# A change to a kernel

A Trainium2 kernel in raw Bass. Each change is traced through the code before it is run; then its result is given, and at the end why.

## The inputs

From the reference program:

~~~python
D_MODEL = 1024
BATCH = 1
SEQ = 256
DEPTH = 1
DEC_BATCH = 1
DEC_SEQ = 1024
PAST_LEN = 512
GRID_W = 64
HEAD_DIM = 64
ATTN_SCALE = HEAD_DIM ** -0.5
EPS = 1e-6
NA_HEADS = 8
NA_WIDTH = NA_HEADS * HEAD_DIM
NA_KH = 8
NA_KW = 16
NA_QCB = 16
NA_KCB = 32
NA_NCB = GRID_W // NA_QCB
WA_Q_HEADS = 8
WA_KV_HEADS = 2
WA_GROUP = WA_Q_HEADS // WA_KV_HEADS
WA_WIDTH = WA_Q_HEADS * HEAD_DIM
WA_KV_WIDTH = WA_KV_HEADS * HEAD_DIM
WINDOW = 128
WA_BLOCK = 128
ROPE_HALF = HEAD_DIM // 2
ROPE_BASE = 10000.0
IN_SPLITS = (NA_WIDTH, NA_WIDTH, NA_WIDTH, NA_WIDTH,
             WA_WIDTH, WA_KV_WIDTH, WA_KV_WIDTH, WA_WIDTH,
             D_MODEL, D_MODEL)
D_IN = 4 * NA_WIDTH + 2 * WA_WIDTH + 2 * WA_KV_WIDTH + 2 * D_MODEL
kernel_name = "hybrid_natten_swa_diffusion_step"
_drawn_inputs = setup_inputs
def setup_inputs(seed: int = 0) -> dict:
    key = jax.random.key(seed)
    ks = jax.random.split(key, 20)
    f32 = jnp.float32
    nrm = lambda k, shp, s: jax.random.normal(k, shp, f32) * s
    return {
        "x_prompt": nrm(ks[0], (BATCH, SEQ, D_MODEL), 1.0),
        "x_sample": nrm(ks[1], (DEC_BATCH, DEC_SEQ, D_MODEL), 1.0),
        "cache_a_k": nrm(ks[2], (DEC_BATCH, DEPTH, PAST_LEN, NA_HEADS, HEAD_DIM), 1.0),
        "cache_a_v": nrm(ks[3], (DEC_BATCH, DEPTH, PAST_LEN, NA_HEADS, HEAD_DIM), 1.0),
        "cache_b_k": nrm(ks[4], (DEC_BATCH, DEPTH, PAST_LEN, WA_KV_HEADS, HEAD_DIM), 1.0),
        "cache_b_v": nrm(ks[5], (DEC_BATCH, DEPTH, PAST_LEN, WA_KV_HEADS, HEAD_DIM), 1.0),
        "c": nrm(ks[6], (DEC_BATCH, D_MODEL), 1.0),
        "c_ctx": nrm(ks[7], (D_MODEL,), 1.0),
        "w_ada": nrm(ks[8], (DEPTH, D_MODEL, 3 * D_MODEL), D_MODEL ** -0.5),
        "b_ada": nrm(ks[9], (DEPTH, 3 * D_MODEL), 0.02),
        "w_in": nrm(ks[10], (DEPTH, D_MODEL, D_IN), D_MODEL ** -0.5),
        "rpb_a": nrm(ks[11], (DEPTH, NA_HEADS, 2 * NA_KH - 1, 2 * NA_KW - 1), 0.1),
        "sink_b": nrm(ks[12], (DEPTH, WA_Q_HEADS), 0.5),
        "w_br_a": nrm(ks[13], (DEPTH, NA_WIDTH, D_MODEL), NA_WIDTH ** -0.5),
        "w_br_b": nrm(ks[14], (DEPTH, WA_WIDTH, D_MODEL), WA_WIDTH ** -0.5),
        "w_out": nrm(ks[15], (DEPTH, D_MODEL, D_MODEL), D_MODEL ** -0.5),
        "final_norm_g": 1.0 + nrm(ks[16], (D_MODEL,), 0.02),
    }
def setup_inputs(seed=0):
    import zlib
    import numpy as np
    out = dict(_drawn_inputs(seed))
    spreads = {}
    factors = {'cache_a_k': 3.364,
     'cache_a_v': 3.015,
     'cache_b_k': 3.808,
     'cache_b_v': 3.406,
     'rpb_a': 64.0,
     'sink_b': 28.856,
     'final_norm_g': 8.197}
    for name, (base, spread) in spreads.items():
        noise = np.random.default_rng([zlib.crc32(name.encode()), seed]).standard_normal(out[name].shape)
        drawn = base * np.exp(spread * noise) if base else spread * noise
        out[name] = __import__('jax').numpy.asarray(drawn.astype(out[name].dtype))
    for name, factor in factors.items():
        out[name] = (out[name] * factor).astype(out[name].dtype)
    return out
~~~

## The kernel

This version passes the check below. Parts that the changes do not touch are left out, as marked.

~~~python
from contextlib import ExitStack
import numpy as np
import concourse.bass as bass
from concourse import mybir
F32 = mybir.dt.float32
F32R = mybir.dt.float32r
ALU = mybir.AluOpType
ACT = mybir.ActivationFunctionType
AX = mybir.AxisListType
P = 128
D = 1024
KD = D // P
LAT, PROMPT = 1024, 256
TOK = LAT + PROMPT
PAST = 512
HD = 64
GRID_W = 64
ROWS = LAT // GRID_W
NA_HEADS, NA_KH, NA_KW = 8, 8, 16
QR, QC = 8, 16
KR, KC = 12, 32
NCB = GRID_W // QC
KC0 = [min(max(j * QC - (KC - QC) // 2, 0), GRID_W - KC) for j in range(NCB)]
BIAS_TYPE = [0, 1, 1, 2]
TYPE_BLOCK = [0, 1, 3]
TYPE_OFF = [KC0[j] - j * QC for j in TYPE_BLOCK]
BR, BC = 16, 48
WINDOW = 128
NB = KR * KC
SW = PAST + NB
PAIRS = 4
EPS = 1e-6
QSCALE = -(HD ** -0.5)
BIG = 1e30
VH = 10
UNIT = 320
UNITS = TOK // UNIT
GROUPS = [(0, 512), (512, 512), (1024, 256)]
GATE_BLOCKS = 24
GPP = 3
STEPS = 10
CHUNKS = [1, 1] + [4] * 8
CHUNK0 = [sum(CHUNKS[:s]) for s in range(STEPS)]
NCHUNK = sum(CHUNKS)
def split_mm(eng, out, lhs, rhs, n_k, begun=None):
    for k in range(n_k):
        for i, (a, b) in enumerate(((0, 0), (0, 1), (1, 0))):
            mm = eng.matmul(out, lhs(a, k), rhs(b, k), start=(k == 0 and i == 0), stop=(k == n_k - 1 and i == 2))
            if begun is not None and k == 0 and i == 0:
                mm.then_inc(begun, 1)
    return mm
def split(eng, hi, lo, src, one, hi_sem, hi_value, lo_sem):
    eng.tensor_tensor(hi, src, one[:, :].to_broadcast(list(src.shape)), ALU.mult).then_inc(hi_sem, 1)
    eng.wait_ge(hi_sem, hi_value)
    eng.tensor_tensor(lo, src, hi.bitcast(F32), ALU.subtract).then_inc(lo_sem, 1)
def startup(nc, io, hm, ident, wv, wkb):
    with ExitStack() as ctx:
        def sb(name, shape, dt=F32):
            return ctx.enter_context(nc.sbuf_tensor(name, shape, dt))
        def ps(name, shape):
            return ctx.enter_context(nc.psum_tensor(name, shape, F32))
        def sem(name):
            return nc.alloc_semaphore(name=name)
        XG = [(0, 4), (4, 4), (8, 2)]
# ... lines 65 to 75 left out
        ss = sb("ss", [P, 12])
        rms = sb("rms", [P, 12])
        rstd = sb("rstd", [P, 12])
        epsc = sb("epsc", [P, 1])
        one = sb("one", [P, 1])
# ... lines 81 to 83 left out
        small_in, ident_in, kraw_in, eps_set = sem("small_in"), sem("ident_in"), sem("kraw_in"), sem("eps_set")
        x_in = [sem(f"x_in{g}") for g in range(3)]
        wada_in = [sem(f"wada_in{i}") for i in range(4)]
        vraw_in = [sem(f"vraw_in{i}") for i in range(2)]
        silu_done, wada_used, mod_row, mod_t, mod_c, mod_ready = (
            sem(n) for n in ("silu_done", "wada_used", "mod_row", "mod_t", "mod_c", "mod_ready"))
        sq_done, rms_done, rstd_done, xn_done, xt_done = (
            sem(n) for n in ("sq_done", "rms_done", "rstd_done", "xn_done", "xt_done"))
        h_done, hi_done, lo_done, v_hi, v_lo, k_hi, k_lo = (
            sem(n) for n in ("h_done", "hi_done", "lo_done", "v_hi", "v_lo", "k_hi", "k_lo"))
        block = ctx.enter_context(nc.Block())
# ... lines 95 to 124 left out
        def _(pool):
            pool.memset(epsc[:, :], EPS).then_inc(eps_set, 1)
            pool.memset(one[:, :], 1.0).then_inc(eps_set, 1)
            pool.wait_ge(eps_set, 2)
            for k in range(KD):
                pool.wait_ge(vraw_in[k % 2], 16 * (k // 2 + 1))
                split(pool, wv[:, 0, k, :], wv[:, 1, k, :], vraw[:, k % 2, :], one, v_hi, k + 1, v_lo)
            pool.wait_ge(kraw_in, 16)
            split(pool, wkb[:, 0, :], wkb[:, 1, :], kraw[:, :], one, k_hi, 1, k_lo)
# ... lines 134 to 163 left out
        def _(pe):
            pe.wait_ge(silu_done, 1)
            for i in range(2 * KD):
                k, half = i // 2, i % 2
                pe.wait_ge(wada_in[i % 4], 16 * (i // 4 + 1))
                for c in range(2):
                    mm = pe.matmul(mod_ps[0:2, 2 * half + c, :], scol[:, k, :], wada[:, i % 4, c * 512:(c + 1) * 512],
                                   start=(k == 0), stop=(k == KD - 1))
                mm.then_inc(wada_used, 1)
            pe.wait_ge(ident_in, 16)
            pe.wait_ge(mod_row, 1)
            for b in range(2 * KD):
                mm = pe.transpose(mod_ps[:, 0, 2 * b:2 * b + 2], modrow[0:2, b * P:(b + 1) * P], ident[0:2, 0:2])
            mm.then_inc(mod_t, 1)
            for i, (g, k) in enumerate(chunks):
                pe.wait_ge(xn_done, XG[g][0] + XG[g][1])
                if i >= 2:
                    pe.wait_ge(h_done, i - 1)
                for t in range(XG[g][1]):
                    mm = pe.transpose(t_ps[:, i % 2, t * P:(t + 1) * P], x[:, g % 2, t, k * P:(k + 1) * P], ident[:, :])
                mm.then_inc(xt_done, 1)
# ... lines 185 to 216 left out
def values(nc, io, hm, wv, wkb):
    with ExitStack() as ctx:
        def sb(name, shape, dt=F32):
            return ctx.enter_context(nc.sbuf_tensor(name, shape, dt))
        def ps(name, shape):
            return ctx.enter_context(nc.psum_tensor(name, shape, F32))
        def sem(name):
            return nc.alloc_semaphore(name=name)
# ... lines 225 to 235 left out
        small_in, table_in, silu_done = sem("v_small_in"), sem("v_table_in"), sem("v_silu")
        wg_in = [sem(f"wg_in{i}") for i in range(2)]
        wg_used, g_row, g_out = sem("wg_used"), sem("g_row"), sem("g_out")
        mm_done, v_hi, v_lo, v_copy = sem("v_mm"), sem("v_hi2"), sem("v_lo2"), sem("v_copy")
# ... lines 240 to 243 left out
        block = ctx.enter_context(nc.Block())
        TT = TOK // P
        NU = 2 * TT
        HW = VH * HD // 2
# ... lines 248 to 305 left out
        def _(act):
            act.wait_ge(small_in, 32)
            act.activation(gsc[:, :, :], gcc[:, :, :], ACT.Silu).then_inc(silu_done, 1)
            for u in range(NU):
                t, n = u // 2, u % 2
                act.wait_ge(mm_done, u + 1)
                if t >= 2 and n == 0:
                    act.wait_ge(v_out[t % 2], 16 * (t // 2))
                if t * P >= LAT:
                    act.activation(vout[:, t - LAT // P, n * HW:(n + 1) * HW], v_ps[:, u % 4, 0:HW], ACT.Copy
                                   ).then_inc(v_copy, 1)
                act.activation(vst[:, t % 2, 5 * n:5 * n + 5, 0:HD],
                               v_ps[:, u % 4, 0:HW].rearrange("p (h c) -> p h c", c=HD), ACT.Copy).then_inc(v_hi, 1)
            for g, (t0, n) in enumerate(GROUPS):
                act.wait_ge(mm_done, NU + g + 1)
                if g == 1:
                    act.wait_ge(k_lo, 1)
                if g == 2:
                    act.wait_ge(k_lo, 2)
                act.activation((rot if g == 2 else raw)[:, 0:n], v_ps[:, (NU + g) % 4, 0:n], ACT.Copy).then_inc(k_raw, 1)
        @block.gpsimd
        def _(pool):
            pool.wait_ge(table_in, 32)
            for g, (t0, n) in enumerate(GROUPS[:2]):
                pool.wait_ge(k_swp, g + 1)
                pool.tensor_tensor(swp[:, :], swp[:, :], sin[:, t0:t0 + n], ALU.mult).then_inc(k_sin, 1)
# ... lines 332 to 360 left out
def pairs(nc, io, hm, ident, branch):
    A = branch == "a"
    with ExitStack() as ctx:
        def sb(name, shape, dt=F32):
            return ctx.enter_context(nc.sbuf_tensor(f"{name}_{branch}", shape, dt))
        def ps(name, shape):
            return ctx.enter_context(nc.psum_tensor(f"{name}_{branch}", shape, F32))
        def sem(name):
            return nc.alloc_semaphore(name=f"{name}_{branch}")
        w = sb("w", [P, 3, 2, D], F32R)
        wraw = sb("wraw", [P, D])
# ... lines 372 to 376 left out
        CH = 2 if A else 1
# ... lines 378 to 385 left out
        one, qscale = sb("one", [P, 1]), sb("qscale", [P, 1])
# ... lines 387 to 410 left out
        PROJ = 2 if A else 1
        TILES = PROJ + GPP
        SLOT = [0, 1, 2, 0, 1] if A else [0, 1, 2, 1]
        NG = PROJ * 3
# ... lines 415 to 418 left out
        w_in, q_in = sem("w_in"), sem("q_in")
        craw_in, w_hi, w_lo = sem("craw_in"), sem("w_hi"), sem("w_lo")
        w_begun, w_scaled = sem("w_begun"), sem("w_scaled")
# ... lines 422 to 429 left out
        esk_done, den_done, r_done, p_done = sem("esk_done"), sem("den_done"), sem("r_done"), sem("p_done")
# ... lines 431 to 436 left out
        nsk_done, ones_set = sem("nsk_done"), sem("ones_set")
        block = ctx.enter_context(nc.Block())
        base = 0 if A else PAIRS
        def grid(ap, r0, nr, c0, ncol):
            return ap[..., 0:LAT].rearrange("p (r c) -> p r c", c=GRID_W)[:, r0:r0 + nr, c0:c0 + ncol]
# ... lines 442 to 707 left out
                def high(s, chunks):
                    for c in chunks:
                        n = CHUNK0[s] + c
                        cols = len(chunk_blocks(s)[c]) * P
                        act.wait_ge(t_done, p * NCHUNK + n + 1)
                        if c == 0:
                            act.wait_ge(pva_done, p * STEPS + s)
                        if c == 2:
                            act.wait_ge(pvb_done, p * (STEPS - 2) + s - 2)
                        act.activation(pt[:, 0, c * 512:c * 512 + cols], t_ps[:, n % 2, 0:cols], ACT.Copy
                                       ).then_inc(hi_done, 1)
# ... lines 719 to 829 left out
                def low(s, chunks):
                    for c in chunks:
                        n = CHUNK0[s] + c
                        cols = len(chunk_blocks(s)[c]) * P
                        dve.wait_ge(hi_done, p * NCHUNK + n + 1)
                        dve.tensor_tensor(pt[:, 1, c * 512:c * 512 + cols], t_ps[:, n % 2, 0:cols],
                                          pt[:, 0, c * 512:c * 512 + cols].bitcast(F32), ALU.subtract).then_inc(lo_done, 1)
# ... lines 837 to 918 left out
def merge(nc, io, mg):
    with ExitStack() as ctx:
        def sb(name, shape, dt=F32):
            return ctx.enter_context(nc.sbuf_tensor(f"{name}_m", shape, dt))
        def sem(name):
            return nc.alloc_semaphore(name=f"{name}_m")
        og = sb("og", [P, 2, KD, TOK], F32R)
        wraw = sb("wraw", [P, 2, D])
        w = sb("w", [P, 2, 2, D], F32R)
        gt = sb("gt", [P, 2, 2, 512])
        tp = sb("tp", [P, 2, 2, 512])
        one = sb("one", [P, 1])
        ones_set = sem("ones_set")
        ya = ctx.enter_context(nc.psum_tensor("ya", [P, 4, 512], F32))
        yb = ctx.enter_context(nc.psum_tensor("yb", [P, 4, 512], F32))
        wraw_in = [sem("wraw_in0"), sem("wraw_in1")]
        gt_in = [sem("gt_in0"), sem("gt_in1")]
        w_hi, w_lo, w_begun = sem("w_hi"), sem("w_lo"), sem("w_begun")
        act_done, prod, summed, hi, lo, y_done = (sem(n) for n in ("act", "prod", "summed", "hi", "lo", "y_done"))
        block = ctx.enter_context(nc.Block())
        PIECES = [(e, t0, n) for e in range(2) for t0, n in GROUPS]
        TURNS = KD // 2
        NP = 6 * TURNS
        @block.sync
        def _(sp):
            def load_w(jj, e):
                sp.wait_ge(w_lo, jj * 2)
                sp.dma_start(wraw[:, e, :], io["w_br"][jj * 2 + e]).then_inc(wraw_in[e], 16)
            with sp.Fori(0, TURNS) as b:
                for n, (e, t0, tn) in enumerate(PIECES):
                    if n < 2:
                        sp.wait_ge(prod, b * 6)
                    else:
                        sp.wait_ge(prod, b * 6 + n - 1)
                    sp.dma_start(gt[:, n % 2, 0, 0:tn], io["o_d"][b * 2 + e, :, t0:t0 + tn]).then_inc(gt_in[n % 2], 16)
                    sp.dma_start(gt[:, n % 2, 1, 0:tn], io["gates_d"][b * 2 + e, :, t0:t0 + tn]).then_inc(gt_in[n % 2], 16)
            with sp.Fori(0, TURNS) as jj:
                for n, (e, t0, tn) in enumerate(PIECES):
                    if n % 3 == 0:
                        load_w(jj, e)
                    if n < 2:
                        sp.wait_ge(prod, NP + jj * 12)
                    else:
                        sp.wait_ge(prod, NP + jj * 12 + 2 * (n - 1))
                    for which in range(2):
                        sp.dma_start(gt[:, n % 2, which, 0:tn],
                                     io["gates_d"][jj * 2 + (8 + 8 * which + e), :, t0:t0 + tn]).then_inc(gt_in[n % 2], 16)
        @block.scalar
        def _(act):
            with act.Fori(0, TURNS) as b:
                for n, (e, t0, tn) in enumerate(PIECES):
                    act.wait_ge(gt_in[n % 2], (b * 3 + n // 2 + 1) * 32)
                    act.activation(gt[:, n % 2, 1, 0:tn], gt[:, n % 2, 1, 0:tn], ACT.Silu).then_inc(act_done, 1)
            with act.Fori(0, TURNS) as jj:
                for n, (e, t0, tn) in enumerate(PIECES):
                    act.wait_ge(gt_in[n % 2], (jj * 3 + n // 2 + 1 + NP // 2) * 32)
                    act.activation(gt[:, n % 2, :, 0:tn], gt[:, n % 2, :, 0:tn], ACT.Sigmoid).then_inc(act_done, 1)
                    act.wait_ge(summed, jj * 6 + n + 1)
                    act.activation(mg[:, 0, jj * 2 + e, t0:t0 + tn], tp[:, n % 2, 0, 0:tn], ACT.Copy).then_inc(hi, 1)
        @block.gpsimd
        def _(pool):
            pool.memset(one[:, :], 1.0).then_inc(ones_set, 1)
            pool.wait_ge(ones_set, 1)
            with pool.Fori(0, TURNS) as b:
                for n, (e, t0, tn) in enumerate(PIECES):
                    pool.wait_ge(hi, b * 6 + n + 1)
                    pool.tensor_tensor(og[:, 1, b * 2 + e, t0:t0 + tn], tp[:, n % 2, 0, 0:tn],
                                       og[:, 0, b * 2 + e, t0:t0 + tn].bitcast(F32), ALU.subtract).then_inc(lo, 1)
            with pool.Fori(0, TURNS) as jj:
                for e in range(2):
                    pool.wait_ge(wraw_in[e], (jj + 1) * 16)
                    pool.wait_ge(w_begun, jj * 2 + e)
                    split(pool, w[:, e, 0, :], w[:, e, 1, :], wraw[:, e, :], one, w_hi, jj * 2 + e + 1, w_lo)
                for n, (e, t0, tn) in enumerate(PIECES):
                    pool.wait_ge(hi, NP + jj * 6 + n + 1)
                    pool.tensor_tensor(mg[:, 1, jj * 2 + e, t0:t0 + tn], tp[:, n % 2, 0, 0:tn],
                                       mg[:, 0, jj * 2 + e, t0:t0 + tn].bitcast(F32), ALU.subtract).then_inc(lo, 1)
        @block.tensor
        def _(pe):
            pe.wait_ge(lo, NP)
            with pe.Fori(0, TURNS) as jj:
                for n, (e, t0, tn) in enumerate(PIECES):
                    if n % 3 == 0:
                        pe.wait_ge(w_lo, jj * 2 + e + 1)
                    pe.wait_ge(prod, NP + jj * 12 + (2 * (n - 3) if n > 3 else 0))
                    for br, y in ((0, ya), (1, yb)):
                        split_mm(pe, y[:, n % 4, 0:tn], lambda a, k: w[:, e, a, (4 * br + k) * P:(4 * br + k + 1) * P],
                                 lambda b, k: og[:, b, 4 * br + k, t0:t0 + tn], 4,
                                 w_begun if n % 3 == 0 and br == 0 else None).then_inc(y_done, 1)
        @block.vector
        def _(dve):
            with dve.Fori(0, TURNS) as b:
                for n, (e, t0, tn) in enumerate(PIECES):
                    dve.wait_ge(act_done, b * 6 + n + 1)
                    if n < 2:
                        dve.wait_ge(lo, b * 6)
                    else:
                        dve.wait_ge(lo, b * 6 + n - 1)
                    dve.tensor_tensor(tp[:, n % 2, 0, 0:tn], gt[:, n % 2, 0, 0:tn], gt[:, n % 2, 1, 0:tn], ALU.mult
                                      ).then_inc(prod, 1)
                    dve.wait_ge(prod, b * 6 + n + 1)
                    dve.tensor_copy(og[:, 0, b * 2 + e, t0:t0 + tn], tp[:, n % 2, 0, 0:tn]).then_inc(hi, 1)
            with dve.Fori(0, TURNS) as jj:
                for n, (e, t0, tn) in enumerate(PIECES):
                    dve.wait_ge(act_done, NP + jj * 6 + n + 1)
                    dve.wait_ge(y_done, (jj * 6 + n) * 2 + 2)
                    if n < 2:
                        dve.wait_ge(lo, NP + jj * 6)
                    else:
                        dve.wait_ge(lo, NP + jj * 6 + n - 1)
                    for br, y in ((0, ya), (1, yb)):
                        dve.tensor_tensor(tp[:, n % 2, br, 0:tn], y[:, n % 4, 0:tn], gt[:, n % 2, br, 0:tn], ALU.mult
                                          ).then_inc(prod, 1)
                    dve.wait_ge(prod, NP + (jj * 6 + n) * 2 + 2)
                    dve.tensor_tensor(tp[:, n % 2, 0, 0:tn], tp[:, n % 2, 0, 0:tn], tp[:, n % 2, 1, 0:tn], ALU.add
                                      ).then_inc(summed, 1)
def output(nc, io, mg):
    with ExitStack() as ctx:
        def sb(name, shape, dt=F32):
            return ctx.enter_context(nc.sbuf_tensor(f"{name}_o", shape, dt))
        def sem(name):
            return nc.alloc_semaphore(name=f"{name}_o")
        wraw = sb("wraw", [P, 2, D])
        w = sb("w", [P, 2, KD, D], F32R)
        x = sb("x", [P, 2, D])
        y = sb("y", [P, 2, D])
        gate = sb("gate", [P, 2 * D])
        gain = sb("gain", [P, D])
        sq = sb("sq", [P, D])
        ss, rms, rstd = sb("ss", [P, 2]), sb("rms", [P, 2]), sb("rstd", [P, 2])
        epsc = sb("eps", [P, 1])
        y_ps = ctx.enter_context(nc.psum_tensor("y_ps", [P, 4, D], F32))
        wraw_in = [sem("wraw_in0"), sem("wraw_in1")]
        x_in = [sem("x_in0"), sem("x_in1")]
        y_out = [sem("y_out0"), sem("y_out1")]
        rows_in, eps_set, w_hi, w_lo, mm_done, gated, res, sq_done, rms_done, r_done, y_done = (
            sem(n) for n in ("rows_in", "eps_set", "w_hi", "w_lo", "mm", "gated", "res", "sq", "rms", "r", "y"))
        block = ctx.enter_context(nc.Block())
        TT = TOK // P
        TURNS = TT // 2
        @block.sync
        def _(sp):
            for k in range(KD):
                if k >= 2:
                    sp.wait_ge(w_lo, k - 1)
                sp.dma_start(wraw[:, k % 2, :], io["w_out"][:, k, :]).then_inc(wraw_in[k % 2], 16)
            sp.dma_start(gate[:, :], io["gate_d"].rearrange("a b -> (a b)").rearrange("(o n) -> o n", o=1).to_broadcast([P, 2 * D])
                         ).then_inc(rows_in, 16)
            sp.dma_start(gain[:, :], io["gain"].to_broadcast([P, D])).then_inc(rows_in, 16)
            with sp.Fori(0, TURNS) as i:
                for e in range(2):
                    sp.wait_ge(res, i * 2)
                    sp.dma_start(x[:, e, :], io["x"][bass.ds(i * 256 + e * P, P), :]).then_inc(x_in[e], 16)
                for e in range(2):
                    sp.wait_ge(y_done, i * 2 + e + 1)
                    sp.dma_start(io["y"][bass.ds(i * 256 + e * P, P), :], y[:, e, :]).then_inc(y_out[e], 16)
            sp.wait_ge(y_out[0], TURNS * 16)
            sp.wait_ge(y_out[1], TURNS * 16)
        @block.gpsimd
        def _(pool):
            pool.memset(epsc[:, :], EPS).then_inc(eps_set, 1)
            with pool.Fori(0, TURNS) as i:
                for e in range(2):
                    pool.wait_ge(x_in[e], (i + 1) * 16)
                    pool.wait_ge(gated, i * 2 + e + 1)
                    pool.tensor_tensor(y[:, e, :], y[:, e, :], x[:, e, :], ALU.add).then_inc(res, 1)
        @block.tensor
        def _(pe):
            for t in range(TT):
                if t == 0:
                    pe.wait_ge(w_lo, KD)
                if t >= 4:
                    pe.wait_ge(gated, t - 3)
                for n in range(2):
                    mm = split_mm(pe, y_ps[:, t % 4, n * 512:(n + 1) * 512], lambda a, k: mg[:, a, k, t * P:(t + 1) * P],
                                  lambda b, k: w[:, b, k, n * 512:(n + 1) * 512], KD)
                mm.then_inc(mm_done, 1)
        @block.scalar
        def _(act):
            for k in range(KD):
                act.wait_ge(wraw_in[k % 2], 16 * (k // 2 + 1))
                act.activation(w[:, 0, k, :], wraw[:, k % 2, :], ACT.Copy).then_inc(w_hi, 1)
            act.wait_ge(eps_set, 1)
            with act.Fori(0, TURNS) as i:
                for e in range(2):
                    act.wait_ge(res, i * 2 + e + 1)
                    act.wait_ge(r_done, i * 2)
                    act.activation(sq[:, :], y[:, e, :], ACT.Square, accum_out=ss[:, e:e + 1]).then_inc(sq_done, 1)
                    act.wait_ge(sq_done, i * 2 + e + 1)
                    act.activation(rms[:, e:e + 1], ss[:, e:e + 1], ACT.Sqrt, bias=epsc[:, 0:1], scale=1.0 / D
                                   ).then_inc(rms_done, 1)
        @block.vector
        def _(dve):
            for k in range(KD):
                dve.wait_ge(w_hi, k + 1)
                dve.tensor_tensor(w[:, 1, k, :], wraw[:, k % 2, :], w[:, 0, k, :].bitcast(F32), ALU.subtract
                                  ).then_inc(w_lo, 1)
            dve.wait_ge(rows_in, 32)
            with dve.Fori(0, TURNS) as i:
                for e in range(2):
                    dve.wait_ge(mm_done, i * 2 + e + 1)
                    dve.wait_ge(y_out[e], i * 16)
                    dve.tensor_tensor(y[:, e, :], y_ps[:, bass.ds((i % 2) * 2 + e, 1), :].rearrange("p a b -> p (a b)"),
                                      gate[:, bass.ds((i // 4) * D, D)], ALU.mult).then_inc(gated, 1)
                for e in range(2):
                    dve.wait_ge(rms_done, i * 2 + e + 1)
                    dve.reciprocal(rstd[:, e:e + 1], rms[:, e:e + 1]).then_inc(r_done, 1)
                    dve.wait_ge(r_done, i * 2 + e + 1)
                    dve.scalar_tensor_tensor(out=y[:, e, :], in0=y[:, e, :], scalar=rstd[:, e:e + 1], in1=gain[:, :],
                                             op0=ALU.mult, op1=ALU.mult).then_inc(y_done, 1)
def build(nc, io):
    before = nc.snapshot_sems()
    with ExitStack() as ctx:
        hm = ctx.enter_context(nc.sbuf_tensor("h", [P, 2, KD, TOK], F32R))
        ident = ctx.enter_context(nc.sbuf_tensor("ident_sb", [P, P], F32))
        with ExitStack() as first:
            wv = first.enter_context(nc.sbuf_tensor("wv", [P, 2, KD, VH * HD], F32R))
            wkb = first.enter_context(nc.sbuf_tensor("wkb", [P, 2, D], F32R))
# ... lines 1137 to 1142 left out
    with ExitStack() as ctx:
        mg = ctx.enter_context(nc.sbuf_tensor("mg", [P, 2, KD, TOK], F32R))
        merge(nc, io, mg)
        output(nc, io, mg)
def constants():
# ... lines 1148 to 1163 left out
    half = HD // 2
# ... lines 1165 to 1169 left out
    c["cos"] = np.tile(np.concatenate([cos, cos], 1).reshape(HD, LAT), (2, 1))
    c["sin"] = np.tile(np.concatenate([-sin, sin], 1).reshape(HD, LAT), (2, 1))
# ... lines 1172 to 1202 left out
SCRATCH = {"v_d": [TOK, VH * 2 * HD], "kb_d": [2, 2, HD, TOK], "gates_d": [GATE_BLOCKS, P, TOK],
           "o_d": [KD, P, TOK], "gate_d": [2, D]}
OUTS = {"y": [TOK, D], "new_ak": [PAIRS, P, PROMPT], "new_av": [PROMPT, 8 * HD], "new_bk": [P, PROMPT],
        "new_bv": [PROMPT, 2 * HD]}
def kernel(**inputs):
# ... lines 1208 to 1211 left out
    io = {}
    for name, a in arrays.items():
        io[name[3:]] = nc.dram_tensor(name, list(a.shape), mybir.dt.from_np(a.dtype), kind="ExternalInput").ap()
    for name, shape in SCRATCH.items():
        io[name] = nc.dram_tensor(name, shape, F32, kind="Internal").ap()
    for name, shape in OUTS.items():
        io[name] = nc.dram_tensor(name, shape, F32, kind="ExternalOutput").ap()
# ... lines 1219 to 1226 left out
~~~

## The check

Each version is built for the chip and then run in the instruction-level simulator with its race detector on. The run must end, and the outputs must be finite and agree with the reference within bounds. A version can fail by a data race, a semaphore race, a deadlock, NaN or inf, wrong values, a read of memory that it has not written, or a refusal by the build. The simulator fills memory that was never written with NaN and refuses most reads of bytes that still belong to an earlier tile.

## Change 1, to the kernel above

~~~diff
--- before.py
+++ after.py
@@ -916,216 +916,279 @@
                     if s > 0:
                         low(s - 1, range(2, CHUNKS[s - 1]))
                 add_halves(STEPS - 1)
-def merge(nc, io, mg):
+def finish(nc, io):
     with ExitStack() as ctx:
         def sb(name, shape, dt=F32):
-            return ctx.enter_context(nc.sbuf_tensor(f"{name}_m", shape, dt))
+            return ctx.enter_context(nc.sbuf_tensor(f"{name}_f", shape, dt))
         def sem(name):
-            return nc.alloc_semaphore(name=f"{name}_m")
-        og = sb("og", [P, 2, KD, TOK], F32R)
-        wraw = sb("wraw", [P, 2, D])
-        w = sb("w", [P, 2, 2, D], F32R)
-        gt = sb("gt", [P, 2, 2, 512])
-        tp = sb("tp", [P, 2, 2, 512])
-        one = sb("one", [P, 1])
-        ones_set = sem("ones_set")
-        ya = ctx.enter_context(nc.psum_tensor("ya", [P, 4, 512], F32))
-        yb = ctx.enter_context(nc.psum_tensor("yb", [P, 4, 512], F32))
-        wraw_in = [sem("wraw_in0"), sem("wraw_in1")]
-        gt_in = [sem("gt_in0"), sem("gt_in1")]
-        w_hi, w_lo, w_begun = sem("w_hi"), sem("w_lo"), sem("w_begun")
-        act_done, prod, summed, hi, lo, y_done = (sem(n) for n in ("act", "prod", "summed", "hi", "lo", "y_done"))
+            return nc.alloc_semaphore(name=f"{name}_f")
+        CT = 256
+        CHUNKS_ = TOK // CT
+        PIECES = 4
+        GSLOTS = 4
+        wb = sb("wb", [P, 2, KD, D], F32R)
+        wo = sb("wo", [P, 2, KD, D], F32R)
+        og = sb("og", [P, 2, KD, CT], F32R)
+        oz = sb("oz", [P, 2, 2, 2, CT])
+        gt = sb("gt", [P, GSLOTS, 2, CT])
+        tp = sb("tp", [P, 2, 2, CT])
+        mg = sb("mg", [P, 2, KD, CT], F32R)
+        x, y = sb("x", [P, 2, D]), sb("y", [P, 2, D])
+        gate, gain = sb("gate", [P, D]), sb("gain", [P, D])
+        ss, rms, rstd = sb("ss", [P, 2]), sb("rms", [P, 2]), sb("rstd", [P, 2])
+        epsc = sb("eps", [P, 1])
+        b_ps = ctx.enter_context(nc.psum_tensor("b_ps", [P, 2, 2, 512], F32))
+        y_ps = ctx.enter_context(nc.psum_tensor("y_ps", [P, 2, D], F32))
+        w_in = [sem(f"w_in{s}") for s in range(4)]
+        w_hi, w_lo_dve, w_lo_pool = sem("w_hi"), sem("w_lo_dve"), sem("w_lo_pool")
+        oz_in = [sem("oz_in0"), sem("oz_in1")]
+        silu_done, og_prod, og_hi, og_lo = (sem(n) for n in ("silu", "og_prod", "og_hi", "og_lo"))
+        gt_in = [sem(f"gt_in{s}") for s in range(GSLOTS)]
+        sig_done, b_done, b_prod, summed, mg_hi, mg_lo = (
+            sem(n) for n in ("sig", "b_done", "b_prod", "summed", "mg_hi", "mg_lo"))
+        x_in, y_out = [sem("x_in0"), sem("x_in1")], [sem("y_out0"), sem("y_out1")]
+        gate_in, gain_in, eps_set = sem("gate_in"), sem("gain_in"), sem("eps_set")
+        y_mm, gated, res, sq_done, rms_done, r_done, y_done = (
+            sem(n) for n in ("y_mm", "gated", "res", "sq", "rms", "r", "y"))
         block = ctx.enter_context(nc.Block())
-        PIECES = [(e, t0, n) for e in range(2) for t0, n in GROUPS]
-        TURNS = KD // 2
-        NP = 6 * TURNS
+        WT = 2 * KD
+        DVE_TILES = [m for m in range(WT) if m < KD or m % 2 == 0]
+        POOL_TILES = [m for m in range(WT) if m not in DVE_TILES]
+        AHEAD = 3
+        EXTRA = [[3], [4], [5], [6, 8], [7, 9], [10, 11], [12, 13], [14, 15]]
+        def raw_w(m):
+            return (x, y)[m % 4 // 2][:, m % 2, :]
+        def parts(m):
+            w = wb if m < KD else wo
+            return w[:, 0, m % KD, :], w[:, 1, m % KD, :]
+        def wait_split(eng, m):
+            if m in DVE_TILES:
+                eng.wait_ge(w_lo_dve, DVE_TILES.index(m) + 1)
+            else:
+                eng.wait_ge(w_lo_pool, POOL_TILES.index(m) + 1)
+        def turns(eng, body):
+            body(0, True, False)
+            with eng.Fori(1, CHUNKS_ - 1) as i:
+                body(i, False, False)
+            body(CHUNKS_ - 1, False, True)
         @block.sync
         def _(sp):
-            def load_w(jj, e):
-                sp.wait_ge(w_lo, jj * 2)
-                sp.dma_start(wraw[:, e, :], io["w_br"][jj * 2 + e]).then_inc(wraw_in[e], 16)
-            with sp.Fori(0, TURNS) as b:
-                for n, (e, t0, tn) in enumerate(PIECES):
-                    if n < 2:
-                        sp.wait_ge(prod, b * 6)
+            def load_w(m):
+                if m >= 4:
+                    wait_split(sp, m - 4)
+                src = io["w_br"][m] if m < KD else io["w_out"][:, m - KD, :]
+                sp.dma_start(raw_w(m), src).then_inc(w_in[m % 4], 16)
+            def load_oz(i, n):
+                tok = bass.ds(i * CT, CT)
+                srcs = [io[d][2 * n:2 * n + 2, :, tok].rearrange("b p t -> p b t") for d in ("o_d", "gates_d")]
+                if not (isinstance(i, int) and i == 0 and n < 2):
+                    sp.wait_ge(og_lo, i * PIECES + n - 1)
+                for which in range(2):
+                    sp.dma_start(oz[:, n % 2, which, :, :], srcs[which]).then_inc(oz_in[n % 2], 16)
+            def load_gt(i, j):
+                src = io["gates_d"][8:24, :, bass.ds(i * CT, CT)].rearrange("(w j) p t -> j p w t", w=2)[j]
+                if not (isinstance(i, int) and i == 0 and j < GSLOTS):
+                    sp.wait_ge(b_prod, i * 2 * KD + 2 * (j - GSLOTS + 1))
+                sp.dma_start(gt[:, j % GSLOTS, :, :], src).then_inc(gt_in[j % GSLOTS], 16)
+            load_oz(0, 0)
+            load_oz(0, 1)
+            load_w(0)
+            load_w(1)
+            load_oz(0, 2)
+            load_oz(0, 3)
+            for j in range(GSLOTS):
+                load_gt(0, j)
+                load_w(j + 2)
+            def body(i, first, last):
+                for j in range(GSLOTS, KD):
+                    if first:
+                        load_w(j + 2)
+                        load_w(j + 6)
+                    load_gt(i, j)
+                if first:
+                    for m in range(KD + 6, WT):
+                        load_w(m)
+                    sp.dma_start(gain[:, :], io["gain"].to_broadcast([P, D])).then_inc(gain_in, 16)
+                if not last:
+                    load_oz(i + 1, 0)
+                    load_oz(i + 1, 1)
+                for e in range(2):
+                    src = io["x"][bass.ds(i * CT + e * P, P), :]
+                    if first:
+                        wait_split(sp, WT - 1 - e)
+                        wait_split(sp, WT - 3 - e)
                     else:
-                        sp.wait_ge(prod, b * 6 + n - 1)
-                    sp.dma_start(gt[:, n % 2, 0, 0:tn], io["o_d"][b * 2 + e, :, t0:t0 + tn]).then_inc(gt_in[n % 2], 16)
-                    sp.dma_start(gt[:, n % 2, 1, 0:tn], io["gates_d"][b * 2 + e, :, t0:t0 + tn]).then_inc(gt_in[n % 2], 16)
-            with sp.Fori(0, TURNS) as jj:
-                for n, (e, t0, tn) in enumerate(PIECES):
-                    if n % 3 == 0:
-                        load_w(jj, e)
-                    if n < 2:
-                        sp.wait_ge(prod, NP + jj * 12)
-                    else:
-                        sp.wait_ge(prod, NP + jj * 12 + 2 * (n - 1))
-                    for which in range(2):
-                        sp.dma_start(gt[:, n % 2, which, 0:tn],
-                                     io["gates_d"][jj * 2 + (8 + 8 * which + e), :, t0:t0 + tn]).then_inc(gt_in[n % 2], 16)
+                        sp.wait_ge(sq_done, i * 2 + e - 1)
+                    sp.dma_start(x[:, e, :], src).then_inc(x_in[e], 16)
+                stream = io["gate_d"][bass.ds(i // (LAT // CT), 1), :].to_broadcast([P, D])
+                if not first:
+                    sp.wait_ge(gated, i * 4)
+                sp.dma_start(gate[:, :], stream).then_inc(gate_in, 16)
+                if not last:
+                    load_oz(i + 1, 2)
+                    load_oz(i + 1, 3)
+                    for j in range(GSLOTS):
+                        load_gt(i + 1, j)
+                for e in range(2):
+                    dst = io["y"][bass.ds(i * CT + e * P, P), :]
+                    sp.wait_ge(y_done, i * 2 + e + 1)
+                    sp.dma_start(dst, y[:, e, :]).then_inc(y_out[e], 16)
+            turns(sp, body)
+            sp.wait_ge(y_out[0], CHUNKS_ * 16)
+            sp.wait_ge(y_out[1], CHUNKS_ * 16)
         @block.scalar
         def _(act):
-            with act.Fori(0, TURNS) as b:
-                for n, (e, t0, tn) in enumerate(PIECES):
-                    act.wait_ge(gt_in[n % 2], (b * 3 + n // 2 + 1) * 32)
-                    act.activation(gt[:, n % 2, 1, 0:tn], gt[:, n % 2, 1, 0:tn], ACT.Silu).then_inc(act_done, 1)
-            with act.Fori(0, TURNS) as jj:
-                for n, (e, t0, tn) in enumerate(PIECES):
-                    act.wait_ge(gt_in[n % 2], (jj * 3 + n // 2 + 1 + NP // 2) * 32)
-                    act.activation(gt[:, n % 2, :, 0:tn], gt[:, n % 2, :, 0:tn], ACT.Sigmoid).then_inc(act_done, 1)
-                    act.wait_ge(summed, jj * 6 + n + 1)
-                    act.activation(mg[:, 0, jj * 2 + e, t0:t0 + tn], tp[:, n % 2, 0, 0:tn], ACT.Copy).then_inc(hi, 1)
+            def silu(i, n):
+                act.wait_ge(oz_in[n % 2], (i * (PIECES // 2) + n // 2 + 1) * 32)
+                act.activation(oz[:, n % 2, 1, :, :], oz[:, n % 2, 1, :, :], ACT.Silu).then_inc(silu_done, 1)
+            def high(m):
+                act.wait_ge(w_in[m % 4], (m // 4 + 1) * 16)
+                act.activation(parts(m)[0], raw_w(m), ACT.Copy).then_inc(w_hi, 1)
+            def sigmoid(i, j):
+                act.wait_ge(gt_in[j % GSLOTS], (i * (KD // GSLOTS) + j // GSLOTS + 1) * 16)
+                act.activation(gt[:, j % GSLOTS, :, :], gt[:, j % GSLOTS, :, :], ACT.Sigmoid).then_inc(sig_done, 1)
+            silu(0, 0)
+            silu(0, 1)
+            high(0)
+            silu(0, 2)
+            silu(0, 3)
+            high(1)
+            high(2)
+            act.wait_ge(eps_set, 1)
+            def body(i, first, last):
+                sigmoid(i, 0)
+                for j in range(KD):
+                    if j + 1 < KD:
+                        sigmoid(i, j + 1)
+                    act.wait_ge(summed, i * KD + j + 1)
+                    act.activation(mg[:, 0, j, :], tp[:, j % 2, 0, :], ACT.Copy).then_inc(mg_hi, 1)
+                    if first:
+                        for m in EXTRA[j]:
+                            high(m)
+                if not last:
+                    for n in range(PIECES):
+                        silu(i + 1, n)
+                for e in range(2):
+                    act.wait_ge(res, i * 4 + 2 * e + 2)
+                    act.activation(x[:, e, :], y[:, e, :], ACT.Square, accum_out=ss[:, e:e + 1]).then_inc(sq_done, 1)
+                    act.wait_ge(sq_done, i * 2 + e + 1)
+                    if not first:
+                        act.wait_ge(r_done, i * 2 + e - 1)
+                    act.activation(rms[:, e:e + 1], ss[:, e:e + 1], ACT.Sqrt, bias=epsc[:, 0:1], scale=1.0 / D
+                                   ).then_inc(rms_done, 1)
+            turns(act, body)
         @block.gpsimd
         def _(pool):
-            pool.memset(one[:, :], 1.0).then_inc(ones_set, 1)
-            pool.wait_ge(ones_set, 1)
-            with pool.Fori(0, TURNS) as b:
-                for n, (e, t0, tn) in enumerate(PIECES):
-                    pool.wait_ge(hi, b * 6 + n + 1)
-                    pool.tensor_tensor(og[:, 1, b * 2 + e, t0:t0 + tn], tp[:, n % 2, 0, 0:tn],
-                                       og[:, 0, b * 2 + e, t0:t0 + tn].bitcast(F32), ALU.subtract).then_inc(lo, 1)
-            with pool.Fori(0, TURNS) as jj:
-                for e in range(2):
-                    pool.wait_ge(wraw_in[e], (jj + 1) * 16)
-                    pool.wait_ge(w_begun, jj * 2 + e)
-                    split(pool, w[:, e, 0, :], w[:, e, 1, :], wraw[:, e, :], one, w_hi, jj * 2 + e + 1, w_lo)
-                for n, (e, t0, tn) in enumerate(PIECES):
-                    pool.wait_ge(hi, NP + jj * 6 + n + 1)
-                    pool.tensor_tensor(mg[:, 1, jj * 2 + e, t0:t0 + tn], tp[:, n % 2, 0, 0:tn],
-                                       mg[:, 0, jj * 2 + e, t0:t0 + tn].bitcast(F32), ALU.subtract).then_inc(lo, 1)
+            def og_low(i, n):
+                pool.wait_ge(og_hi, i * PIECES + n + 1)
+                pool.tensor_tensor(og[:, 1, 2 * n:2 * n + 2, :], oz[:, n % 2, 0, :, :],
+                                   og[:, 0, 2 * n:2 * n + 2, :].bitcast(F32), ALU.subtract).then_inc(og_lo, 1)
+            pool.memset(epsc[:, :], EPS).then_inc(eps_set, 1)
+            for n in range(PIECES):
+                og_low(0, n)
+            def body(i, first, last):
+                for j in range(KD):
+                    pool.wait_ge(b_prod, (i * KD + j) * 2 + 2)
+                    pool.tensor_tensor(tp[:, j % 2, 0, :], tp[:, j % 2, 0, :], tp[:, j % 2, 1, :], ALU.add
+                                       ).then_inc(summed, 1)
+                    pool.wait_ge(mg_hi, i * KD + j + 1)
+                    pool.tensor_tensor(mg[:, 1, j, :], tp[:, j % 2, 0, :], mg[:, 0, j, :].bitcast(F32), ALU.subtract
+                                       ).then_inc(mg_lo, 1)
+                    if first:
+                        for m in EXTRA[j]:
+                            if m in POOL_TILES:
+                                pool.wait_ge(w_hi, m + 1)
+                                hi, lo = parts(m)
+                                pool.tensor_tensor(lo, raw_w(m), hi.bitcast(F32), ALU.subtract).then_inc(w_lo_pool, 1)
+                if not last:
+                    for n in range(PIECES):
+                        og_low(i + 1, n)
+            turns(pool, body)
         @block.tensor
         def _(pe):
-            pe.wait_ge(lo, NP)
-            with pe.Fori(0, TURNS) as jj:
-                for n, (e, t0, tn) in enumerate(PIECES):
-                    if n % 3 == 0:
-                        pe.wait_ge(w_lo, jj * 2 + e + 1)
-                    pe.wait_ge(prod, NP + jj * 12 + (2 * (n - 3) if n > 3 else 0))
-                    for br, y in ((0, ya), (1, yb)):
-                        split_mm(pe, y[:, n % 4, 0:tn], lambda a, k: w[:, e, a, (4 * br + k) * P:(4 * br + k + 1) * P],
-                                 lambda b, k: og[:, b, 4 * br + k, t0:t0 + tn], 4,
-                                 w_begun if n % 3 == 0 and br == 0 else None).then_inc(y_done, 1)
+            def body(i, first, last):
+                for j in range(KD):
+                    if first:
+                        wait_split(pe, j)
+                    for br in range(2):
+                        if j == 0:
+                            pe.wait_ge(og_lo, i * PIECES + 2 * br + 2)
+                        if not (first and j < 2):
+                            pe.wait_ge(b_prod, 2 * (i * KD + j - 2) + br + 1)
+                        split_mm(pe, b_ps[:, j % 2, br, 0:CT],
+                                 lambda a, k: wb[:, a, j, (4 * br + k) * P:(4 * br + k + 1) * P],
+                                 lambda b, k: og[:, b, 4 * br + k, :], 4).then_inc(b_done, 1)
+                for e in range(2):
+                    for n in range(2):
+                        if not first:
+                            pe.wait_ge(gated, i * 4 + 2 * e + n - 3)
+                        for k in range(KD):
+                            if e == 0 and n == 0:
+                                pe.wait_ge(mg_lo, i * KD + k + 1)
+                                if first:
+                                    wait_split(pe, KD + k)
+                            for q, (a, b) in enumerate(((0, 0), (0, 1), (1, 0))):
+                                mm = pe.matmul(y_ps[:, e, n * 512:(n + 1) * 512], mg[:, a, k, e * P:(e + 1) * P],
+                                               wo[:, b, k, n * 512:(n + 1) * 512],
+                                               start=(k == 0 and q == 0), stop=(k == KD - 1 and q == 2))
+                        mm.then_inc(y_mm, 1)
+            turns(pe, body)
         @block.vector
         def _(dve):
-            with dve.Fori(0, TURNS) as b:
-                for n, (e, t0, tn) in enumerate(PIECES):
-                    dve.wait_ge(act_done, b * 6 + n + 1)
-                    if n < 2:
-                        dve.wait_ge(lo, b * 6)
-                    else:
-                        dve.wait_ge(lo, b * 6 + n - 1)
-                    dve.tensor_tensor(tp[:, n % 2, 0, 0:tn], gt[:, n % 2, 0, 0:tn], gt[:, n % 2, 1, 0:tn], ALU.mult
-                                      ).then_inc(prod, 1)
-                    dve.wait_ge(prod, b * 6 + n + 1)
-                    dve.tensor_copy(og[:, 0, b * 2 + e, t0:t0 + tn], tp[:, n % 2, 0, 0:tn]).then_inc(hi, 1)
-            with dve.Fori(0, TURNS) as jj:
-                for n, (e, t0, tn) in enumerate(PIECES):
-                    dve.wait_ge(act_done, NP + jj * 6 + n + 1)
-                    dve.wait_ge(y_done, (jj * 6 + n) * 2 + 2)
-                    if n < 2:
-                        dve.wait_ge(lo, NP + jj * 6)
-                    else:
-                        dve.wait_ge(lo, NP + jj * 6 + n - 1)
-                    for br, y in ((0, ya), (1, yb)):
-                        dve.tensor_tensor(tp[:, n % 2, br, 0:tn], y[:, n % 4, 0:tn], gt[:, n % 2, br, 0:tn], ALU.mult
-                                          ).then_inc(prod, 1)
-                    dve.wait_ge(prod, NP + (jj * 6 + n) * 2 + 2)
-                    dve.tensor_tensor(tp[:, n % 2, 0, 0:tn], tp[:, n % 2, 0, 0:tn], tp[:, n % 2, 1, 0:tn], ALU.add
-                                      ).then_inc(summed, 1)
-def output(nc, io, mg):
-    with ExitStack() as ctx:
-        def sb(name, shape, dt=F32):
-            return ctx.enter_context(nc.sbuf_tensor(f"{name}_o", shape, dt))
-        def sem(name):
-            return nc.alloc_semaphore(name=f"{name}_o")
-        wraw = sb("wraw", [P, 2, D])
-        w = sb("w", [P, 2, KD, D], F32R)
-        x = sb("x", [P, 2, D])
-        y = sb("y", [P, 2, D])
-        gate = sb("gate", [P, 2 * D])
-        gain = sb("gain", [P, D])
-        sq = sb("sq", [P, D])
-        ss, rms, rstd = sb("ss", [P, 2]), sb("rms", [P, 2]), sb("rstd", [P, 2])
-        epsc = sb("eps", [P, 1])
-        y_ps = ctx.enter_context(nc.psum_tensor("y_ps", [P, 4, D], F32))
-        wraw_in = [sem("wraw_in0"), sem("wraw_in1")]
-        x_in = [sem("x_in0"), sem("x_in1")]
-        y_out = [sem("y_out0"), sem("y_out1")]
-        rows_in, eps_set, w_hi, w_lo, mm_done, gated, res, sq_done, rms_done, r_done, y_done = (
-            sem(n) for n in ("rows_in", "eps_set", "w_hi", "w_lo", "mm", "gated", "res", "sq", "rms", "r", "y"))
-        block = ctx.enter_context(nc.Block())
-        TT = TOK // P
-        TURNS = TT // 2
-        @block.sync
-        def _(sp):
-            for k in range(KD):
-                if k >= 2:
-                    sp.wait_ge(w_lo, k - 1)
-                sp.dma_start(wraw[:, k % 2, :], io["w_out"][:, k, :]).then_inc(wraw_in[k % 2], 16)
-            sp.dma_start(gate[:, :], io["gate_d"].rearrange("a b -> (a b)").rearrange("(o n) -> o n", o=1).to_broadcast([P, 2 * D])
-                         ).then_inc(rows_in, 16)
-            sp.dma_start(gain[:, :], io["gain"].to_broadcast([P, D])).then_inc(rows_in, 16)
-            with sp.Fori(0, TURNS) as i:
+            def gate_o(i, n):
+                dve.wait_ge(silu_done, i * PIECES + n + 1)
+                dve.tensor_tensor(oz[:, n % 2, 0, :, :], oz[:, n % 2, 0, :, :], oz[:, n % 2, 1, :, :], ALU.mult
+                                  ).then_inc(og_prod, 1)
+                dve.wait_ge(og_prod, i * PIECES + n + 1)
+                if n == 0 and not (isinstance(i, int) and i == 0):
+                    dve.wait_ge(b_done, i * 2 * KD)
+                dve.tensor_copy(og[:, 0, 2 * n:2 * n + 2, :], oz[:, n % 2, 0, :, :]).then_inc(og_hi, 1)
+            def low(m):
+                dve.wait_ge(w_hi, m + 1)
+                hi, lo = parts(m)
+                dve.tensor_tensor(lo, raw_w(m), hi.bitcast(F32), ALU.subtract).then_inc(w_lo_dve, 1)
+            gate_o(0, 0)
+            gate_o(0, 1)
+            low(0)
+            gate_o(0, 2)
+            gate_o(0, 3)
+            low(1)
+            low(2)
+            def body(i, first, last):
+                for j in range(KD):
+                    dve.wait_ge(sig_done, i * KD + j + 1)
+                    if not (first and j < 2):
+                        dve.wait_ge(mg_lo, i * KD + j - 1)
+                    for br in range(2):
+                        dve.wait_ge(b_done, (i * KD + j) * 2 + br + 1)
+                        dve.tensor_tensor(tp[:, j % 2, br, :], b_ps[:, j % 2, br, 0:CT], gt[:, j % GSLOTS, br, :], ALU.mult
+                                          ).then_inc(b_prod, 1)
+                    if first:
+                        for m in EXTRA[j]:
+                            if m in DVE_TILES:
+                                low(m)
+                if not last:
+                    for n in range(PIECES):
+                        gate_o(i + 1, n)
+                if first:
+                    dve.wait_ge(gain_in, 16)
+                dve.wait_ge(gate_in, (i + 1) * 16)
                 for e in range(2):
-                    sp.wait_ge(res, i * 2)
-                    sp.dma_start(x[:, e, :], io["x"][bass.ds(i * 256 + e * P, P), :]).then_inc(x_in[e], 16)
-                for e in range(2):
-                    sp.wait_ge(y_done, i * 2 + e + 1)
-                    sp.dma_start(io["y"][bass.ds(i * 256 + e * P, P), :], y[:, e, :]).then_inc(y_out[e], 16)
-            sp.wait_ge(y_out[0], TURNS * 16)
-            sp.wait_ge(y_out[1], TURNS * 16)
-        @block.gpsimd
-        def _(pool):
-            pool.memset(epsc[:, :], EPS).then_inc(eps_set, 1)
-            with pool.Fori(0, TURNS) as i:
-                for e in range(2):
-                    pool.wait_ge(x_in[e], (i + 1) * 16)
-                    pool.wait_ge(gated, i * 2 + e + 1)
-                    pool.tensor_tensor(y[:, e, :], y[:, e, :], x[:, e, :], ALU.add).then_inc(res, 1)
-        @block.tensor
-        def _(pe):
-            for t in range(TT):
-                if t == 0:
-                    pe.wait_ge(w_lo, KD)
-                if t >= 4:
-                    pe.wait_ge(gated, t - 3)
-                for n in range(2):
-                    mm = split_mm(pe, y_ps[:, t % 4, n * 512:(n + 1) * 512], lambda a, k: mg[:, a, k, t * P:(t + 1) * P],
-                                  lambda b, k: w[:, b, k, n * 512:(n + 1) * 512], KD)
-                mm.then_inc(mm_done, 1)
-        @block.scalar
-        def _(act):
-            for k in range(KD):
-                act.wait_ge(wraw_in[k % 2], 16 * (k // 2 + 1))
-                act.activation(w[:, 0, k, :], wraw[:, k % 2, :], ACT.Copy).then_inc(w_hi, 1)
-            act.wait_ge(eps_set, 1)
-            with act.Fori(0, TURNS) as i:
-                for e in range(2):
-                    act.wait_ge(res, i * 2 + e + 1)
-                    act.wait_ge(r_done, i * 2)
-                    act.activation(sq[:, :], y[:, e, :], ACT.Square, accum_out=ss[:, e:e + 1]).then_inc(sq_done, 1)
-                    act.wait_ge(sq_done, i * 2 + e + 1)
-                    act.activation(rms[:, e:e + 1], ss[:, e:e + 1], ACT.Sqrt, bias=epsc[:, 0:1], scale=1.0 / D
-                                   ).then_inc(rms_done, 1)
-        @block.vector
-        def _(dve):
-            for k in range(KD):
-                dve.wait_ge(w_hi, k + 1)
-                dve.tensor_tensor(w[:, 1, k, :], wraw[:, k % 2, :], w[:, 0, k, :].bitcast(F32), ALU.subtract
-                                  ).then_inc(w_lo, 1)
-            dve.wait_ge(rows_in, 32)
-            with dve.Fori(0, TURNS) as i:
-                for e in range(2):
-                    dve.wait_ge(mm_done, i * 2 + e + 1)
-                    dve.wait_ge(y_out[e], i * 16)
-                    dve.tensor_tensor(y[:, e, :], y_ps[:, bass.ds((i % 2) * 2 + e, 1), :].rearrange("p a b -> p (a b)"),
-                                      gate[:, bass.ds((i // 4) * D, D)], ALU.mult).then_inc(gated, 1)
-                for e in range(2):
+                    dve.wait_ge(x_in[e], (i + 1) * 16)
+                    if not first:
+                        dve.wait_ge(y_out[e], i * 16)
+                    for n in range(2):
+                        half = slice(n * 512, (n + 1) * 512)
+                        dve.wait_ge(y_mm, i * 4 + 2 * e + n + 1)
+                        dve.tensor_tensor(y[:, e, half], y_ps[:, e, half], gate[:, half], ALU.mult).then_inc(gated, 1)
+                        dve.wait_ge(gated, i * 4 + 2 * e + n + 1)
+                        dve.tensor_tensor(y[:, e, half], y[:, e, half], x[:, e, half], ALU.add).then_inc(res, 1)
                     dve.wait_ge(rms_done, i * 2 + e + 1)
                     dve.reciprocal(rstd[:, e:e + 1], rms[:, e:e + 1]).then_inc(r_done, 1)
                     dve.wait_ge(r_done, i * 2 + e + 1)
                     dve.scalar_tensor_tensor(out=y[:, e, :], in0=y[:, e, :], scalar=rstd[:, e:e + 1], in1=gain[:, :],
                                              op0=ALU.mult, op1=ALU.mult).then_inc(y_done, 1)
+            turns(dve, body)
 def build(nc, io):
     before = nc.snapshot_sems()
     with ExitStack() as ctx:
@@ -1140,10 +1203,7 @@
         nc.clear_and_free_semaphores(nc.allocated_since(before))
         nc.all_engine_barrier()
         pairs(nc, io, hm, ident, "b")
-    with ExitStack() as ctx:
-        mg = ctx.enter_context(nc.sbuf_tensor("mg", [P, 2, KD, TOK], F32R))
-        merge(nc, io, mg)
-        output(nc, io, mg)
+    finish(nc, io)
 def constants():
     c = {"ident": np.eye(P, dtype=np.float32)}
     qr, qc = np.arange(P) // QC, np.arange(P) % QC
~~~

### Trace

1. The diff, hunk by hunk.
- `merge` and `output` go. `finish` replaces them, working in 5 chunks of CT=256 tokens.
- Buffers: `wb`, `wo`, `og`, `oz`, `gt` (4 slots), `tp`, `mg`, `x`, `y`, `gate`, `gain`, small columns. PSUM: `b_ps`, `y_ps`. 37 semaphores.
- Helpers: `raw_w` (weight staging in `x`/`y`), `parts`, `wait_split`, `EXTRA`, `turns`.
- sync: `load_w`, `load_oz`, `load_gt`, x, gate, gain, y stores.
- scalar: `silu`, `high`, `sigmoid`, `mg` high half, Square/Sqrt.
- gpsimd: `og_low`, sum, `mg` low half, odd weight tiles 9 to 15.
- tensor: branch products into `b_ps`, output product into `y_ps`.
- vector: `gate_o`, `low`, branch multiply, gate, residual, norm.
- `build` calls `finish(nc, io)` after the first stack closes.

2. SBUF bytes per partition: `wb` 65536, `wo` 65536, `og` 16384, `oz` 8192, `gt` 8192, `tp` 4096, `mg` 16384, `x`+`y` 16384, `gate`+`gain` 8192. The sum is 208896, and four small columns add 28, giving 208924. The Trainium skill's page on SBUF leaves 224 − 16, about 208 KiB. There are about 3,900 bytes left, enough even if each small column is padded to 32 bytes. `hm` and `ident_sb` belong to the closed stack. PSUM: `b_ps` is 8192 bytes (4 banks), `y_ps` 8192 (4 banks), so exactly 8 banks.

3. Operands. No gpsimd instruction names `b_ps` or `y_ps`. Each vector instruction has at most one PSUM input: `b_ps` with `gt`, `y_ps` with `gate`. `split_mm` writes 256 columns inside one bank, and the output matmul 512 columns, one bank. All SBUF operands start at partition 0.

4. Prelude of `oz`. sync issues `load_oz(0,0)` and `load_oz(0,1)`. `load_oz(0,2)` waits `og_lo` >= 0*4+2−1 = 1, and `load_oz(0,3)` waits 2. Could the reload overwrite slot 0 too early? `og_low(0,0)` follows `og_hi` >= 1, which follows the product and the silu, so all readers are finished. `silu(0,2)` waits `oz_in[0]` >= (0+1+1)*32 = 64, both pairs complete. Nothing is open here.

5. Weight staging. `raw_w`: m%4 = 0, 1, 2, 3 gives x0, x1, y0, y1. `DVE_TILES` = 0..7, 8, 10, 12, 14; `POOL_TILES` = 9, 11, 13, 15. In the prelude sync loads 0, 1, then gt0, w2, gt1, w3, gt2, w4 (waits `w_lo_dve` >= 1), gt3, w5 (waits 2). scalar runs `high(0)`, `high(1)`, `high(2)`; vector runs `low(0)`, `low(1)`, `low(2)`. These waits are met, because `low(0)` and `low(1)` depend only on w0, w1 and the `oz` loads, all issued earlier. The overwrite of x0 by w4 comes after `low(0)`, itself after `high(0)`.

6. First trips of chunk 0. tensor at j=0 waits `w_lo_dve` >= 1, then `og_lo` >= 2 for br=0 (blocks 0 to 3) and >= 4 for br=1. vector waits `sig_done` >= 1 and `b_done` >= 1, 2. gpsimd sums after `b_prod` >= 2. scalar writes `mg` high after `summed` >= 1. At j=2 tensor waits `b_prod` >= 1 and 2, so the `b_ps` banks are free, and vector waits `mg_lo` >= 1 before reusing `tp` slot 0. These close.

7. Now the sync body with `first` true. Its order is:
   `for j in range(GSLOTS, KD)`: `load_w(j + 2)`, `load_w(j + 6)`, `load_gt(i, j)`.
   At j=4 that is w6, w10, gt4. At j=5 it is w7, w11, gt5. At j=6 w8, w12, gt6; at j=7 w9, w13, gt7; after the loop w14, w15.
   `load_w(6)` waits `wait_split(sp, 2)`: `w_lo_dve` >= 3, met by `low(2)`.
   `load_w(10)` waits `wait_split(sp, 6)`: `DVE_TILES.index(6)+1` = 7, so `w_lo_dve` >= 7. Can the seventh increment come while sync stands there, with gt4 not yet issued?

8. Count vector: the prelude gives 3. `EXTRA[0]`=[3], `EXTRA[1]`=[4], `EXTRA[2]`=[5] bring it to 6. The seventh is `low(6)` at j=3, from `EXTRA[3]`=[6, 8]. It first waits `w_hi` >= 7.
   Count scalar: the prelude gives 3, and `high(3)`, `high(4)`, `high(5)` bring `w_hi` to 6. The seventh is `high(6)` in trip j=3.
   scalar's trip j=3 begins with `if j + 1 < KD: sigmoid(i, j + 1)`, that is `sigmoid(0, 4)`. It waits `gt_in[0]` >= (0*2 + 4//4 + 1)*16 = 32.
   `gt_in[0]` holds 16, from `load_gt(0, 0)`. The next increment is `load_gt(0, 4)`, which sync issues only after `load_w(10)`.

9. Is there another source that could break the circle? `gt_in[0]` is incremented only by `load_gt` with j%4 = 0, and no other engine issues it. `w_lo_dve` is incremented only by `low`. `w_hi` is incremented only by `high`, and no high for the seventh count stands before `sigmoid(0, 4)`. `load_gt(0, 4)` itself would wait `b_prod` >= 2, already met, so the wait in front of it alone holds it. The circle is complete:
   sync `w_lo_dve` >= 7, vector `w_hi` >= 7, scalar `gt_in[0]` >= 32, sync.
   No timing avoids it, since each engine's waits are in program order.

10. The other engines at that point. gpsimd needs `mg_hi` >= 4 at j=3, which follows the blocked sigmoid on scalar. vector cannot pass j=3's `low(6)`, though its branch products for j=3 can finish since `sigmoid(0, 3)` ran in trip 2. tensor can run j=3 and then j=4 (`w_lo_dve` >= 5, `b_prod` >= 5) and j=5 (`w_lo_dve` >= 6, `b_prod` >= 7), and stops at j=6 on `w_lo_dve` >= 7.

11. A second order question. `EXTRA[3]` puts 8 before 7. After `high(6)`, `w_hi` is 7, and after `high(8)` it is 8, while `low(8)` waits 9, met only after `high(7)` in scalar's trip j=4. That trip needs `summed` >= 5, thus vector's j=4 products, which follow `low(8)` on vector. Also `load_w(8)` comes on sync after w11, whose wait is `w_lo_dve` >= 8, supplied by `low(8)` itself. So this order closes further circles even past the first. They lie later.

12. Races before the halt. w6 into y0 follows `low(2)`. gt slots 1 to 3 are not reloaded. The `x` loads that share `raw_w` bytes, and the later Fori trips, are never reached. Nothing in steps 4 to 6 was left unordered.

13. Weighing. Space, banks and operands close, and the accesses before the halt are ordered. The fault met first and on every schedule is the circle of step 9, in chunk 0 at j=3, with sync held in `load_w(10)` ahead of `load_gt(0, 4)`. Step 11 gives a second one of the same kind. The forecast is a deadlock.

Verdict before the run: it deadlocks (chance of passing: 2 in 100).

### Result

The version deadlocked.

~~~text
DeadlockException: Deadlock detected!
simulate(): machine quiescent with 31 timeline(s) still parked — deadlock:
  core 0 I-6031: parked on SemWait { wait: SyncWait { sync_type: semaphore, id: 156, ant_name: Some("w_lo_dve_f"), wait_mode: sem_ge_imm, wait_value: Some(7), wait_reg: None }, receive_overhead_ns: 0 }
  core 0 I-6291: parked on SemWait { wait: SyncWait { sync_type: semaphore, id: 164, ant_name: Some("gt_in0_f"), wait_mode: sem_ge_imm, wait_value: Some(32), wait_reg: None }, receive_overhead_ns: 8 }
  core 0 I-6517: parked on SemWait { wait: SyncWait { sync_type: semaphore, id: 172, ant_name: Some("mg_hi_f"), wait_mode: sem_ge_imm, wait_value: Some(4), wait_reg: None }, receive_overhead_ns: 35 }
[cut]
~~~

## Trying a fix

Steps 9 and 11 hold: `w_lo_dve_f` 7 is `load_w(10)`, `gt_in0_f` 32 `sigmoid(0, 4)`, `mg_hi_f` 4 gpsimd at j=3; the rest is cut. The fix puts the body's loads in release order and `EXTRA` in tile order. `x[:, 0]` also waits for tile 15 and 13, never directly for its own tile 12.

~~~diff
--- before.py
+++ after.py
@@ -956,5 +956,5 @@
         POOL_TILES = [m for m in range(WT) if m not in DVE_TILES]
         AHEAD = 3
-        EXTRA = [[3], [4], [5], [6, 8], [7, 9], [10, 11], [12, 13], [14, 15]]
+        EXTRA = [[3], [4], [5], [6, 7], [8, 9], [10, 11], [12, 13], [14, 15]]
         def raw_w(m):
             return (x, y)[m % 4 // 2][:, m % 2, :]
@@ -1004,8 +1004,7 @@
                     if first:
                         load_w(j + 2)
-                        load_w(j + 6)
                     load_gt(i, j)
                 if first:
-                    for m in range(KD + 6, WT):
+                    for m in range(KD + 2, WT):
                         load_w(m)
                     sp.dma_start(gain[:, :], io["gain"].to_broadcast([P, D])).then_inc(gain_in, 16)
@@ -1017,5 +1016,5 @@
                     if first:
                         wait_split(sp, WT - 1 - e)
-                        wait_split(sp, WT - 3 - e)
+                        wait_split(sp, WT - 4 + e)
                     else:
                         sp.wait_ge(sq_done, i * 2 + e - 1)
~~~

Sync now issues w6, gt4, w7, gt5, w8, gt6, w9, gt7, then w10 to w15. Each wait is released in a trip before the one that needs any later load: w10 by `low(6)` at j=3, needed at j=5; w15 by tile 11 at j=5, needed at j=7. `w_hi` counts in tile order. No space changes. The risk is a race in the unreached `Fori` trips, whose counts close on recounting. Chance of passing: 86 in 100.

The patched version passed the check.

The run confirms that the patched version ends without a deadlock or race and with outputs in bounds; it was not run on a chip. The patch cures the fault, and gives up w10 to w13 between the `gt` loads. No run tested a hunk alone. The `WT - 4 + e` hunk makes direct an order that vector's queue and `b_prod` already gave: gpsimd's tile 15 follows vector's `low(12)`.

## Why change 1 failed

The code decides this: each engine meets its waits in program order, so a load may not stand ahead of one that the release of its own slot needs. Before the change `load_w` waited `w_lo` >= `jj * 2`, splits of earlier turns, whose loads were already issued. By the code, mending only the load order or only `EXTRA` leaves a ring.

A chip would hang too: the Trainium skill's page on debugging hangs names unsatisfiable semaphore waits as a usual cause.

The trace in hindsight. The forecast of a deadlock was right. Steps 7 to 9 decided it and hold, as does step 10's `mg_hi` >= 4. Recounted: 208924 bytes, 37 semaphores, and tensor stopping at j=6. Step 11's second ring also holds by the code, but the first run stopped before it. The patched version does not have it, since its `EXTRA` is in tile order. Step 12 left the `x` loads and later trips open; the patched version reached them and passed, with the waits before the first `x` loads altered. No step rested on left-out lines.

To carry over. When loads share one in-order queue, check for each load whose slot wait depends on a later consumer step that no load needed to reach that step, of weights or of data, stands behind it. Check also that tiles are produced in the order that counting waits such as `w_hi` >= m+1 assume.
